# A change to a kernel

A Trainium2 kernel in Tile. Each change is traced through the code before it is run; then its result is given, and at the end why.

## The inputs

From the reference program:

~~~python
D_MODEL = 1024
BATCH = 1
SEQ = 256
DEPTH = 2
N_EVEN = (DEPTH + 1) // 2
N_ODD = DEPTH // 2
GROUP_WIDTH = D_MODEL // 2
RET_HEADS = 4
RET_HEAD_DIM = GROUP_WIDTH // RET_HEADS
RET_W = RET_HEADS * RET_HEAD_DIM
RET_THETA = 10000.0
DIFF_HEADS = 4
DIFF_HEAD_DIM = GROUP_WIDTH // (2 * DIFF_HEADS)
DIFF_V_DIM = 2 * DIFF_HEAD_DIM
DIFF_QK_W = 2 * DIFF_HEADS * DIFF_HEAD_DIM
DIFF_V_W = DIFF_HEADS * DIFF_V_DIM
ROPE_THETA = 500000.0
DIFF_ROT_DIM = DIFF_HEAD_DIM // 4
MLA_HEADS = 4
MLA_Q_RANK = 256
MLA_KV_RANK = 128
MLA_NOPE = 64
MLA_ROPE = 32
MLA_V = GROUP_WIDTH // MLA_HEADS
GLA_HEADS = 4
GLA_K_DIM = GROUP_WIDTH // 2 // GLA_HEADS
GLA_V_DIM = GROUP_WIDTH // GLA_HEADS
GLA_K_W = GLA_HEADS * GLA_K_DIM
GLA_V_W = GLA_HEADS * GLA_V_DIM
GLA_GATE_RANK = 16
GLA_TAU = 16.0
CHUNK = 64
Q_BLOCK = 128
N_GROUPS = 4
EXPERTS_PER_GROUP = 8
N_EXPERTS = N_GROUPS * EXPERTS_PER_GROUP
TOP_K_IN_GROUP = 2
D_EXPERT = 512
MOE_BLOCK = 128
ALPHA = (2.0 * DEPTH) ** 0.25
def setup_inputs(seed=0):
    out = dict(first_inputs(seed))
    for name, value in second_inputs(seed + 1).items():
        if name != "x":
            out[name + "_2"] = value
    return out
def setup_inputs(seed=0):
    import zlib
    import numpy as np
    out = dict(_drawn_inputs(seed))
    spreads = {}
    factors = {'ev_lk1': 6.237,
     'ev_lq2': 6.317,
     'ev_lk2': 2.933,
     'ev_subln': 8.0,
     'od_q_norm': 8.0,
     'od_w_uq': 3.669,
     'od_kv_norm': 8.0,
     'od_gla_w2_f': 4.565,
     'od_gla_w2_b': 4.024,
     'od_gla_norm': 8.0,
     'moe_b_grp': 8.0,
     'moe_b_exp': 8.0,
     'pool_scale_2': 8.0,
     'hgrn_norm_g_2': 8.0}
    for name, (base, spread) in spreads.items():
        noise = np.random.default_rng([zlib.crc32(name.encode()), seed]).standard_normal(out[name].shape)
        drawn = base * np.exp(spread * noise) if base else spread * noise
        out[name] = __import__('jax').numpy.asarray(drawn.astype(out[name].dtype))
    for name, factor in factors.items():
        out[name] = (out[name] * factor).astype(out[name].dtype)
    return out
~~~

## The kernel

This version passes the check below. Parts that the changes do not touch are left out, as marked.

~~~python
import math
from contextlib import ExitStack, contextmanager
import numpy as np
import concourse.bass as bass
import concourse.tile as tile
from concourse import mybir
F32 = mybir.dt.float32
F32R = mybir.dt.float32r
I32 = mybir.dt.int32
U32 = mybir.dt.uint32
AF = mybir.ActivationFunctionType
ALU = mybir.AluOpType
# ... lines 13 to 15 left out
P = 128
T = 256
D = 1024
KC = D // P
# ... lines 20 to 24 left out
EPS_RMS = 1e-6
# ... lines 26 to 28 left out
class Net:
    def __init__(self, tc, es, A, ring=6):
# ... lines 31 to 35 left out
        self.sb = pool("sb", 2)
# ... lines 37 to 45 left out
        self.turn, self.slots = 0, []
        self.pairs, self.late, self.ep = 0, [], None
    def constants(self):
# ... lines 49 to 51 left out
        self.zero = s[:, P + 1:].to_broadcast([P, P])
        nc.gpsimd.memset(s[:, P:P + 1].bitcast(F32), 1.0)
        self.sums = s[:, P:P + 1].to_broadcast([P, P]), s[:, :P]
        self.any = s[:, :P].unsqueeze(1).to_broadcast([P, 4, P])
# ... lines 56 to 70 left out
    def phase(self, slots=""):
        with ExitStack() as es:
            pool = lambda name, bufs: es.enter_context(self.tc.tile_pool(name=self.nm(name), bufs=bufs, reuse_waits="tile"))
            self.turn, self.slots = 0, []
            pools = lambda: (pool("p1", 1), pool("pb", 2), pool("p2", 1))
            if slots:
                more = pool("ring2", max(slots.count("m"), 1))
                xs, ms = ["xl", "xh"], [f"m{i}" for i in range(9)][::-1]
                self.slots = [{"r": (self.ring, "w"), "m": (more, "w"), "w": (self.wk, "wl"), "e": (self.ep, "e"), "h": (None, "h"), "n": (None, "n"), "f": (None, "f")}.get(c) or ((more, ms.pop()) if c == "o" else (self.sb, xs.pop())) for c in slots]
            self.p1, self.pb, self.p2 = pools()
            yield
        self.turn, self.slots = 0, []
    def nm(self, s):
        self.n += 1
        return f"{s}_{self.n}"
    def load(self, src):
        slots = self.slots or [(self.ring, "w")]
        pool, tag = slots[self.turn % len(slots)]
        self.turn += 1
# ... lines 90 to 122 left out
    def split(self, src, n=2048, late=False):
# ... lines 124 to 126 left out
        def part(eng, a, b):
            c = slice(a, b)
            r.append(eng.tensor_tensor(lo[:, c], src[:, c], hi[:, c].bitcast(F32), ALU.subtract))
        r = [nc.scalar.copy(hi[:, :n], src[:, :n])]
        if late:
            self.late += [lambda: part(nc.gpsimd, 0, n // 2), lambda: part(nc.vector, n // 2, n)]
        else:
            part(nc.vector, 0, n)
# ... lines 135 to 139 left out
    def finish(self, n):
        for _ in range(n):
# ... lines 142 to 153 left out
    def take(self, late=False):
        w = self.ready.pop(0)
        if not self.ready:
            self.prepare(late)
        return w
    def mm3(self, out, a, b, start, stop, **k):
        mm = self.nc.tensor.matmul
        mm(out, a[0], b[0], start=start, stop=False, **k)
        mm(out, a[0], b[1], start=False, stop=False, **k)
        mm(out, a[1], b[0], start=False, stop=stop, **k)
# ... lines 164 to 170 left out
    def new_xT(self):
        self.x2 = self.sb.tile([P, KC, 2, T], F32R, tag="x2", name=self.nm("x2"), bufs=1)
        return [self.x2[:, :, i] for i in range(2)]
    def x_halves(self):
        self.new_xT()
        t = self.x2.rearrange("p k i t -> p (k i t)").bitcast(F32)
# ... lines 177 to 186 left out
    def load_gain(self, i, eng=None):
        gain = [self.new_xf().rearrange("p a b -> p (a b)") for _ in range(2)]
# ... lines 189 to 197 left out
    def turned(self, out, src, j):
        self.nc.tensor.matmul(out, src, self.ident, is_transpose=True, start=j == 0, stop=False, skip_group_check=True)
# ... lines 200 to 203 left out
    def keep_busy(self, bank, n, any=None):
        bank = bank.rearrange("p a b -> p (a b)") if len(bank.shape) == 3 else bank
        for _ in range(n):
            self.nc.tensor.matmul(bank, self.zero, self.any if any is None else any, start=True, stop=True)
    def new_xf(self):
        return self.sb.tile([P, 4, P], F32, tag="xf", name=self.nm("xf"), bufs=4)
    def norm(self, acc, ln, parts, out=None, plan=None, order=QUARTERS, first=None, idle=0):
        nc, sm = self.nc, self.sm
        V, S, G = nc.vector, nc.scalar, nc.gpsimd
        z = [self.sb.tile([P, 2, 512], F32, tag="n", name=self.nm("n")) for _ in range(2)]
        gain, offset = ln if out is not None else (ln, self.offset[1])
        tile = lambda sh, name: sm.tile([P] + sh, F32, tag=name, name=self.nm(name))
        st, mv = ([tile(sh, n) for _ in range(2)] for sh, n in (([2, 6], "bn"), ([2], "mv")))
        rs = {}
        xf = [[None] * 2 for _ in range(2)]
# ... lines 219 to 231 left out
        def busy(blk, h, n):
            pts[blk, h] = self.bank([4, P])
            self.keep_busy(pts[blk, h], n)
        def turn(blk, h):
            if (blk, h) not in pts:
                pts[blk, h] = self.bank([4, P])
            for j in range(4):
                self.turned(pts[blk, h][:, j], z[blk][:, h, j * P:(j + 1) * P], j)
            nc.tensor.matmul(pts[blk, h], offset, self.pick[:, 4 * h:4 * h + 4].unsqueeze(2).to_broadcast([P, 4, P]),
                             start=False, stop=True, skip_group_check=True)
# ... lines 242 to 249 left out
        with self.tc.manual_schedule():
# ... lines 251 to 283 left out
            turn(0, 0)
            scaled(0, 1)
            turn(0, 1)
            if plan:
# ... lines 288 to 290 left out
                plan(xf, turn, whole)
# ... lines 292 to 306 left out
            turn(1, 0)
            turn(1, 1)
# ... lines 309 to 321 left out
    def ffn(self, pre, ln_i, out=None):
        with self.phase():
            nc = self.nc
            self.pairs = 1
            o0 = [t[:, 0:T].rearrange("p (g f) -> p g f", g=2) for t in self.pair()]
# ... lines 327 to 330 left out
            xf, (xh, _) = pre(first=first)
            x2 = self.x2
            self.take()
# ... lines 334 to 336 left out
            def do_down(c, hh, hl, pieces):
                if c % 2 == 0 and c not in down:
                    down[c] = self.take()
                dh, dl = down[c - c % 2]
                for blk, h in pieces:
                    s = slice((c % 2) * D + h * 512, (c % 2) * D + h * 512 + 512)
                    bs = slice(blk * P, (blk + 1) * P)
                    self.mm3(acc[blk][h], (hh[:, bs], hl[:, bs]), (dh[:, s], dl[:, s]), False, c == NFC - 1, skip_group_check=True)
# ... lines 345 to 347 left out
            def summed(h, bank):
                nc.vector.tensor_reduce(h, bank.rearrange("p i t -> p t i"), AX.X, ALU.add)
# ... lines 350 to 357 left out
            pair = lambda: [self.pb.tile([P, T], F32, tag=t, name=self.nm(t)) for t in ("sl", "h")]
            sl0, h0 = pair()
            for blk in range(2):
                bs = slice(blk * P, (blk + 1) * P)
# ... lines 362 to 364 left out
            for c in range(1, NFC):
                wh, wl = self.take()
                if c == NFC - 1:
                    down[NFC - KEPT] = self.take()
                sl, h = pair()
                for g, t in enumerate((sl, h)):
                    ps = self.ps.tile([P, 2, T], F32, tag="ps", name=self.nm("gu"))
                    for k in range(KC):
                        s = slice((g * KC + k) * P, (g * KC + k + 1) * P)
                        nc.tensor.matmul(ps, wh[:, s], x2[:, k], start=k == 0, stop=False, skip_group_check=True)
                        nc.tensor.matmul(ps[:, 0], wl[:, s], xh[:, k], start=False, stop=k == KC - 1, skip_group_check=True)
# ... lines 376 to 378 left out
                    if c == 1 and g == 0:
                        pt = self.bank([T])
# ... lines 381 to 389 left out
            down[NFC - 2] = self.take()
# ... lines 391 to 409 left out
    def router(self, w):
# ... lines 411 to 416 left out
        def logits(xf, blk, h):
            if blk == h == 0:
                bank = self.acc.tile([P, 512], F32, tag="a00", name=self.nm("pl"))
                b["pl"] = bank[:, 0:80].rearrange("p (b e) -> p b e", b=2)
                b["pr"] = bank[:, 80:176].rearrange("p (b e) -> p b e", b=3)
# ... lines 422 to 484 left out
    def turn_x(self, xf, blk, h):
        pt = self.bank([512])
# ... lines 487 to 489 left out
    def gather_mm(self, pg, S, xr, q, start, stop):
        per = pg.shape[1]
        for j in range(per):
            for i, v in enumerate(xr):
                for b in range(2):
                    self.nc.tensor.matmul(pg[:, j], v[:, b, q * per + j], S[:, b], start=start and j + i + b == 0,
                                          stop=stop and i == len(xr) - 1 and b == 1, skip_group_check=True)
# ... lines 497 to 503 left out
    def gather(self, S, n, xr, xg, q, s=0):
        pg = self.bank([512 // n, n])
        self.gather_mm(pg, S, xr, q, True, True)
        self.gather_out(pg[:, :, s:], xg[:, :, s:], q)
    def slot_map(self, S, gcol, h=None):
# ... lines 509 to 516 left out
        for i in range(n):
            ST = self.pb.tile([P, 2, P], F32R, tag="ST", name=self.nm("ST"), bufs=3)
            gs = self.pb.tile([P, 1], F32, tag="gs", name=self.nm("gs"), bufs=3)
            for o in range(n):
                src, dst = (slice(64 * k, 64 * k + 64) if n == 2 else slice(0, P) for k in (i, o))
# ... lines 522 to 527 left out
    def expert_in(self, pu, i, xg, ws):
        for half, w in enumerate(ws):
# ... lines 530 to 547 left out
    def expert_down(self, hT, wd, gs, plain=False):
        nc = self.nc
        py = self.ps.tile([P, 512], F32, tag="ps", name=self.nm("py"))
        for j, w in enumerate(wd):
# ... lines 552 to 561 left out
        for jj in range(2):
            r, o = (slice(64 * i, 64 * i + 64) for i in (jj, 1 - jj))
# ... lines 564 to 568 left out
    def combine(self, acc, ST, ys, which=QUARTERS):
        for b, j in which:
            self.nc.tensor.matmul(acc[b][j], ST[:, b], ys[j], start=False, stop=False, skip_group_check=True)
    def combine_last(self, acc, ST, y, b):
        for i, v in enumerate(y):
            for j in range(2):
                r = slice(64 * j, 64 * j + 64)
                self.nc.tensor.matmul(acc[b][j], ST[r, b], v[r], start=False, stop=i == 1, skip_group_check=True)
    def quarters(self, t):
        return [t[:, 512 * q:512 * q + 512] for q in range(4)]
    def load_tiles(self, src, tiles):
        n = len(tiles)
        for i, t in enumerate(tiles):
# ... lines 582 to 591 left out
    def parted_tiles(self, tag):
        if tag == "h":
            return [self.wk.tile([P, 2048], F32R, tag="wh", name=self.nm("w")).bitcast(F32)]
        if tag == "n":
            return [self.sb.tile([P, 2, 512], F32, tag="n", name=self.nm("w")).rearrange("p a b -> p (a b)") for _ in range(2)]
        return [self.new_xf().rearrange("p a b -> p (a b)") for _ in range(4)]
# ... lines 598 to 618 left out
    def _moe(self, pre, wg, wu, wd, ln_i):
# ... lines 620 to 623 left out
        self.turn = len(loaded)
        first = stream[0]
        del stream[:1 + self.turn]
        def fetch(n):
            for _ in range(min(n, len(stream))):
                if len(stream) <= 6 * (E - 9):
                    self.turn += next(i for i in range(len(self.slots)) if self.slots[(self.turn + i) % len(self.slots)][0])
                pool, tag = self.slots[self.turn % len(self.slots)]
                if pool:
                    loaded.append(self.quarters(self.load(stream.pop(0))))
                else:
                    self.turn += 1
                    loaded.append(self.load_tiles(stream.pop(0), self.parted_tiles(tag)))
        w = self.routes
        fetch(len(self.slots) - 3 - self.turn)
# ... lines 639 to 649 left out
        xr = [self.wk.tile([P, 2, KC, P], F32R, tag="wl", name=self.nm("xr")) for _ in range(2)]
        AC, V = nc.scalar, nc.vector
        b0 = {}
        def plan(xf, turn, whole):
            half = lambda t, h: t[:, :, 64 * h:64 * h + 64]
            def raw(blk, h):
                if h == 0:
                    x0.append(self.sb.tile([P, 2, 512], F32, tag="n", name=self.nm("x0")).rearrange("p a b -> p (a b)").rearrange("p (k f) -> p k f", k=KC))
# ... lines 658 to 663 left out
            for h in range(2):
                whole(0, h)
                logits(xf, 0, h)
                turn(1, h)
# ... lines 668 to 689 left out
            for g in range(2):
                pg = self.bank([4, 64])
                for k in range(4):
                    for b in range(2):
                        nc.tensor.matmul(pg[:, k], x0[b][:, 4 * g + k], S0[:, b], start=k + b == 0, stop=b == 1, skip_group_check=True)
# ... lines 695 to 701 left out
        def overflow():
            total = nc.values_load(nbi[0:1, 32:33], min_val=0, max_val=96)
            with tc.If(total > 0):
                ov = [self.sb.tile([P, 2, 512], F32, tag="n", name=self.nm("ov")) for _ in range(2)]
# ... lines 706 to 708 left out
                with tc.For_i(0, E, 1) as e:
                    n_e = nc.values_load(nbi[0:1, bass.ds(e, 1)], min_val=0, max_val=3)
                    with tc.For_i(0, n_e, 1) as b:
# ... lines 712 to 730 left out
                        pu = self.bank([2, 256])
                        for i, v in enumerate((vg, vu)):
# ... lines 733 to 735 left out
                        for i in range(2):
                            for j in range(2):
                                po = self.bank([512])
                                nc.tensor.matmul(po, ST[:, i], y[j], start=True, stop=True)
                                nc.vector.tensor_tensor(ov[i][:, j], ov[i][:, j], po, ALU.add)
                for i in range(2):
                    for j in range(2):
                        nc.tensor.matmul(acc[i][j], self.ident, ov[i][:, j], start=False, stop=False, skip_group_check=True)
# ... lines 744 to 749 left out
        for e in range(E):
            fetch(6 - len(loaded))
            ws = [loaded.pop(0) for _ in range(6)]
# ... lines 753 to 760 left out
            with tc.manual_schedule(engines={PE}):
                pu = self.bank([2, 256])
# ... lines 763 to 795 left out
    def pair(self):
        self.pairs = 1 - self.pairs
        return [self.acc.tile([P, 512], F32, tag=f"a{self.pairs}{h}", name=self.nm("pr")) for h in range(2)]
    def granule_tok(self, x, k0, outs, first, last, blks=(0, 1), w=None, **k):
        n = outs[0].shape[-1]
        wh, wl = w or self.take()
        for blk in blks:
            bs = slice(blk * P, (blk + 1) * P)
            for j in range(4):
                s = slice(j * n, (j + 1) * n)
                self.mm3(outs[blk], (x[0][:, k0 + j, bs], x[1][:, k0 + j, bs]), (wh[:, s], wl[:, s]),
                         first and j == 0, last and j == 3, **k)
    def granule_feat(self, x, k0, outs, first, last):
        wh, wl = self.take()
        for c in range(4):
            for j in range(4):
                s = slice(j * 512 + c * P, j * 512 + c * P + P)
                self.mm3(outs[c // 2][:, c % 2], (wh[:, s], wl[:, s]), (x[0][:, k0 + j], x[1][:, k0 + j]),
                         first and j == 0 and c % 2 == 0, last and j == 3, skip_group_check=True)
    def first_slab(self, pre, n=512, whole=False):
        self.pairs = 1
        o = [t[:, :n] for t in self.pair()]
# ... lines 818 to 823 left out
        for _ in range(1 + whole):
            self.take()
        return xf, x, o
    def rest_slab(self, x, o):
        self.granule_tok(x, 4, o, False, True)
    def slab(self, x, between=(), n=512, feat=False):
        o = [t[:, :n] for t in self.pair()]
        if feat:
            o = [t.rearrange("p (c t) -> p c t", c=2) for t in o]
        f = self.granule_feat if feat else self.granule_tok
        f(x, 0, o, True, False)
        for g in between:
            g()
        f(x, 4, o, False, True)
        return o
    def out_proj(self, mT, ks, acc, ends=None, late=True, both=False):
        skip = dict(skip_group_check=True)
        o = lambda h: [acc[0][h], acc[1][h]]
        if both:
            v = self.take()
            zero = lambda b: self.granule_tok(mT, 4 * ks, o(0), False, not ends, (b,), v, **skip)
        else:
            self.granule_tok(mT, 4 * ks, o(0), False, not ends, **skip)
        w = self.take(late and not ends)
        one = lambda b: self.granule_tok(mT, 4 * ks, o(1), False, not ends, (b,), w, **skip)
        if not ends and both:
            return [lambda b=b: (zero(b), one(b)) for b in range(2)]
# ... lines 851 to 854 left out
    def bank(self, shape):
        return self.ps.tile([P] + shape, F32, tag="ps", name=self.nm("ps"))
# ... lines 857 to 868 left out
    def mean_square_scale(self, z, heads, width, eps, center):
        nc, sm = self.nc, self.sm
        n = 2 * heads
        mv = sm.tile([P, n, 2], F32, tag="msv", name=self.nm("msv"))
        for blk in range(2):
            for h in range(heads):
                st = sm.tile([P, 6], F32, tag="mss", name=self.nm("mss"), bufs=4)
                nc.vector.bn_stats(st, z[blk][:, h * width:(h + 1) * width])
                nc.vector.bn_aggr(mv[:, blk * heads + h], st)
# ... lines 878 to 895 left out
    def transpose_p(self, p):
        nc = self.nc
        pt = self.bank([2, T])
# ... lines 899 to 904 left out
    def rope_tok(self, z, cs, heads, half, eng=None):
        eng = eng or self.nc.gpsimd
        t = self.pb.tile([P, 4, heads, half], F32, tag="rope", name=self.nm("rope"), bufs=1)
        for b in range(2):
            x1, x2 = z[:, b, :, 0:half], z[:, b, :, half:2 * half]
            c = cs[:, 0, b].unsqueeze(1).to_broadcast([P, heads, half])
            s = cs[:, 1, b].unsqueeze(1).to_broadcast([P, heads, half])
            t = self.pb.tile([P, 4, heads, half], F32, tag="rope", name=self.nm("rope"), bufs=1)
            for i, (u, v) in enumerate(((x1, c), (x2, s), (x2, c), (x1, s))):
                eng.tensor_tensor(t[:, i], u, v, ALU.mult)
            eng.tensor_tensor(x1, t[:, 0], t[:, 1], ALU.subtract)
            eng.tensor_tensor(x2, t[:, 2], t[:, 3], ALU.add)
# ... lines 917 to 920 left out
    def _mixer0(self, pre, ln_i, early=lambda t: None):
# ... lines 922 to 925 left out
        e = [self.shared_tile() for _ in range(2)]
# ... lines 927 to 937 left out
        decay = [new([2, T], "decay") for _ in range(4)]
# ... lines 939 to 943 left out
        def decays(last):
# ... lines 945 to 947 left out
            for h in range(4):
                t = pb.tile([P, 2, T], F32, tag="sme", name=self.nm("dtmp"), bufs=4)
                nc.gpsimd.tensor_scalar(t, dist[0], dec[:, h:h + 1], 0.0, ALU.mult, ALU.add)
                nc.vector.scalar_tensor_tensor(decay[h], dist[1], dec[:, 4 + h:5 + h], t, ALU.mult, ALU.add)
                nc.scalar.activation(decay[h], decay[h], AF.Exp)
# ... lines 953 to 969 left out
        def turn(z, zT):
            for h2 in range(2):
                pt = self.bank([2, T])
                for j in range(2):
                    for b in range(2):
                        h = 2 * h2 + j
                        nc.tensor.transpose(pt[:, j, b * P:(b + 1) * P], z[:, b, 2 * h:2 * h + 2].rearrange("p a d -> p (a d)"), self.ident)
                self.evac(zT[:, 2 * h2:2 * h2 + 2], pt, h2)
        od, ro = {}, {}
        pr, pT, rT = {}, {}, {}
        def scores(h):
            e, r = [], []
            for i in range(2):
                rows = slice(64 * i, 64 * i + 64)
                s = self.bank([2, T])
                for b in range(2):
                    nc.tensor.matmul(s[:, b], dT[0][rows, h, b * P:(b + 1) * P], dT[1][rows, h], start=True, stop=True)
                ei, ri = self.softmax_parts(s, 64.0 ** -0.5)
                e.append(ei)
                r.append(ri)
            nc.vector.tensor_scalar(r[1], r[1], nlam, None, ALU.mult)
            for b in range(2):
                nc.scalar.activation(e[0][:, b], e[0][:, b], AF.Copy, scale=r[0][:, b:b + 1])
                nc.vector.scalar_tensor_tensor(e[0][:, b], e[1][:, b], r[1][:, b:b + 1], e[0][:, b], ALU.mult, ALU.add)
            pr[h] = e[0]
        def turn_p(h):
            pT[h] = self.transpose_p(pr[h])
        def values(p, v, o, h):
            if not o:
                o[0] = pb.tile([P, 2, 512], F32, tag="dqk", name=self.nm("o"))
            po = self.bank([2, P])
# ... lines 1001 to 1004 left out
        def diff_norm():
            o = od[0]
            _, rs = self.mean_square_scale([o[:, 0], o[:, 1]], 4, P, EPS_RMS, False)
# ... lines 1008 to 1012 left out
        def rotary(i, o2):
            cb = rot[:, 0].unsqueeze(1).to_broadcast([P, 2, T])
            sb = rot[:, 1].unsqueeze(1).to_broadcast([P, 2, T])
            for c2 in range(2):
# ... lines 1017 to 1019 left out
                nc.vector.tensor_tensor(zz[0:64], zs[64:128], sb[64:128], ALU.mult)
                nc.vector.tensor_tensor(zz[64:128], zs[0:64], sb[0:64], ALU.mult)
                nc.vector.tensor_tensor(z, zs, cb, ALU.mult)
                nc.gpsimd.tensor_tensor(z, z, zz, ALU.add)
        def ret_scores(h):
            st = self.bank([2, T])
            for sb in range(2):
                nc.tensor.matmul(st[:, sb], kT[:, h, sb * P:(sb + 1) * P], qT[:, h], start=True, stop=True)
            rT[h] = pb.tile([P, 2, T], F32, tag="sme", name=self.nm("rpT"), bufs=4)
            nc.vector.scalar_tensor_tensor(rT[h], st, float(RET_SCALE), decay[h], ALU.mult, ALU.mult)
# ... lines 1030 to 1040 left out
        zk = dqk(self.slab(x, [lam, lambda: turn(zq, dT[0])]))
        o = self.slab(x, [lambda: turn(zk, dT[1])])
        last = by_token(dv, o, self.evac)[0]
        scores(0)
        o = self.slab(x, [lambda: scores(1), lambda: decays(last), lambda: turn_p(0)], feat=True)
        rotary(0, o)
        scores(2), turn_p(1), values(pT, dv, od, 0)
        early("eee")
        o = self.slab(x, [lambda: scores(3), lambda: values(pT, dv, od, 1)], feat=True)
        rotary(1, o)
        turn_p(2)
        o = self.slab(x, [lambda: turn_p(3), lambda: values(pT, dv, od, 2)])
# ... lines 1053 to 1056 left out
        o = self.slab(x, [lambda: values(rT, rv, ro, 0), lambda: ret_scores(2), lambda: values(rT, rv, ro, 1), lambda: ret_scores(3),
# ... lines 1058 to 1065 left out
        self.out_proj(mT, 1, acc, lambda b: self.put_T(ro[0][:, b], b, 0, mT))
        parts = self.out_proj(mT, 0, acc)
        return lambda **k: self.norm(acc, ln, parts, order=HALVES, idle=6, **k)
    def decay_consts(self, dirs):
        t = []
        for d in range(dirs):
            t.append(self.p1.tile([P, 512], F32, name=self.nm("cum")))
            self.nc.sync.dma_start(t[d], self.A["c_cum"][d])
        m = self.mask = self.p1.tile([P, 2, T], F32, name=self.nm("mask"))
        self.nc.sync.dma_start(m, self.A["c_mask"])
        return t, m.bitcast(U32)
    def decay_sums(self, g, cum, rev):
        out = []
        for b in range(2):
            ps = self.bank([3, P])
            o = 128 * (1 - b)
            self.nc.tensor.matmul(ps, g[b], cum[:, o:o + 384], start=True, stop=True)
            out.append((ps[:, 0:1], ps[:, 1:3]) if b == 0 else (ps[:, 1:2], ps[:, 0:3:2]))
        return out
    def decay_factors(self, g, cum, qT, kT, rev, scale, most, lim):
        nc, pb = self.nc, self.pb
        sums = self.decay_sums(g, cum, rev)
        mid = pb.tile([P, T], F32, tag="mid", name=self.nm("mid"))
        e = pb.tile([P, 4, T], F32, tag="dfe", name=self.nm("dfe"), bufs=1)
        for b in range(2):
            bs = slice(b * P, (b + 1) * P)
            m1, m23 = sums[b]
            nc.vector.tensor_scalar(mid[:, bs], m1[:, 0], float(lim), -float(lim), ALU.min, ALU.max)
            order = (2, 3) if b == 0 else (3, 2)
            for j in range(2):
                nc.scalar.activation(e[:, order[j], bs], m23[:, j], AF.Exp, scale=float(scale))
        nc.scalar.activation(e[:, 0], mid, AF.Exp, scale=float(scale))
        nc.scalar.activation(e[:, 1], mid, AF.Exp, scale=-float(scale))
        nc.vector.tensor_reduce(most, mid, AX.X, ALU.max, apply_absolute_value=True)
        f = pb.tile([P, 4, T], F32, tag="dff", name=self.nm("dff"))
        nc.vector.tensor_tensor(f[:, 0], e[:, 0], qT, ALU.mult)
        nc.vector.tensor_tensor(f[:, 1], e[:, 1], kT, ALU.mult)
        lo, hi = (qT, kT) if rev else (kT, qT)
        for j, n in ((2, 64), (3, 128)):
            v = lambda z: z.rearrange("p (m c i) -> p m c i", c=2, i=n)
# ... lines 1106 to 1118 stand in the diff
                far = slice(o, o + 64)
# ... lines 1120 to 1134 stand in the diff
        nc.vector.tensor_reduce(m, most, AX.X, ALU.max)
        pt = self.ps.tile([1, P], F32, tag="ps", name=self.nm("dop"))
        nc.tensor.transpose(pt, m, self.ident)
        m1 = sm.tile([1, 1], F32, tag="dom1", name=self.nm("dom1"))
        nc.vector.tensor_reduce(m1, pt, AX.X, ALU.max)
        mi = sm.tile([1, 1], I32, tag="domi", name=self.nm("domi"))
        nc.vector.tensor_scalar(mi, m1, float(lim) * 0.999, 64.0, ALU.is_ge, ALU.mult)
        return mi
    def decay_exact(self, n, g, cum, qT, kT, rev, scale, heads):
        nc, tc, pb = self.nc, self.tc, self.pb
        sums = self.decay_sums(g, cum, rev)
        C = pb.tile([P, T], F32, tag="dxc", name=self.nm("dxc"), bufs=1)
        for b in range(2):
            nc.vector.tensor_copy(C[:, b * P:(b + 1) * P], sums[b][0][:, 0])
        SF = []
        for _ in heads:
            SF.append(pb.tile([P, 2, T], F32, tag="sme", name=self.nm("sf"), bufs=4))
            nc.vector.memset(SF[-1], 0.0)
        blocks = lambda z: z.rearrange("p (n i) -> p n i", i=64)
        with tc.For_i(0, n, 1) as j:
            cj = self.sm.tile([P, 4, 1], F32, tag="dxj", name=self.nm("dxj"))
            kj = self.sm.tile([P, 4, 1], F32, tag="dxk", name=self.nm("dxk"))
            oh = self.sm.tile([P, 2], F32, tag="dxo", name=self.nm("dxo"))
            nc.vector.tensor_copy(cj, blocks(C)[:, :, bass.ds(j, 1)])
            nc.vector.tensor_copy(kj, blocks(kT)[:, :, bass.ds(j, 1)])
            nc.vector.tensor_copy(oh, self.ident.rearrange("p (c i) -> p c i", i=64)[:, :, bass.ds(j, 1)])
            w = pb.tile([P, T], F32, tag="dxw", name=self.nm("dxw"), bufs=1)
            nc.vector.tensor_tensor(blocks(w), blocks(C), cj.to_broadcast([P, 4, 64]), ALU.subtract)
            nc.vector.tensor_scalar(w, w, 0.0, None, ALU.min)
            nc.scalar.activation(w, w, AF.Exp, scale=float(scale))
            nc.vector.tensor_tensor(w, w, qT, ALU.mult)
            nc.vector.tensor_tensor(blocks(w), blocks(w), kj.to_broadcast([P, 4, 64]), ALU.mult)
            for (rows, _), sf in zip(heads, SF):
                ps = self.bank([T])
                nc.tensor.matmul(ps, self.ones[rows], w[rows], start=True, stop=True)
                for b in range(2):
                    for c in range(2):
                        s = slice(128 * b + 64 * c, 128 * b + 64 * c + 64)
                        nc.vector.scalar_tensor_tensor(sf[:, b, s], ps[:, s], oh[:, c:c + 1], sf[:, b, s], ALU.mult, ALU.add)
        mask = pb.tile([P, 2, T], F32, tag="sme", name=self.nm("maskx"), bufs=4)
        nc.vector.memset(mask, 0.0)
        for b in range(2):
            for c in range(2):
                p = slice(64 * c, 64 * c + 64)
                t = slice(128 * b + 64 * c, 128 * b + 64 * c + 64)
                if rev:
# ... lines 1181 to 1183 left out
        for (_, PT), sf in zip(heads, SF):
# ... lines 1185 to 1189 left out
    def _mixer1(self, pre, ln_i, early=lambda t: None):
# ... lines 1191 to 1194 left out
        zT = [p1.tile([96, 4, T], F32, name=self.nm("zT")) for _ in range(2)]
        e = self.shared_tile()
        lT = e[:, 0:3 * T].rearrange("p (k t) -> p k t", k=3)
        qt = e[:, 3 * T:6 * T].rearrange("p (b h d) -> p b h d", b=2, h=4)
# ... lines 1199 to 1218 left out
        kt = e[:, 896:1664].rearrange("p (b h d) -> p b h d", b=2, h=4)
# ... lines 1220 to 1223 left out
        def gates():
# ... lines 1225 to 1228 left out
            for b in range(2):
                pz = self.bank([512])
# ... lines 1231 to 1234 left out
        def latents():
            _, rq = self.mean_square_scale([c[:, b, 0:256] for b in range(2)], 1, 256, EPS_RMS, False)
            _, rk = self.mean_square_scale([c[:, b, 256:384] for b in range(2)], 1, 128, EPS_RMS, False)
            for b in range(2):
                for (s, r, w) in ((slice(0, 256), rq, qn), (slice(256, 384), rk, kvn)):
                    nc.vector.scalar_tensor_tensor(c[:, b, s], c[:, b, s], r[:, b:b + 1], w, ALU.mult, ALU.mult)
            self.rope_tok(kr, cs16, 1, 16)
        def turn_latents():
            for b in range(2):
                pt = self.bank([3, P])
# ... lines 1245 to 1247 left out
        def expand(b):
            bs = slice(b * P, (b + 1) * P)
            pq = self.bank([4, 96])
            for j in range(2):
                nc.tensor.matmul(pq, lT[:, j, bs], wuq[:, j], start=j == 0, stop=j == 1)
            self.evac(qt[:, b], pq, 0)
            for h2 in range(2):
                pk = self.bank([2, 192])
                nc.tensor.matmul(pk, lT[:, 2, bs], wukv[:, 384 * h2:384 * h2 + 384], start=True, stop=True)
                self.evac(kt[:, b, 2 * h2:2 * h2 + 2, 0:64], pk[:, :, 0:64], 0)
                self.evac(v[:, b, 2 * h2:2 * h2 + 2], pk[:, :, 64:192], h2, 1.0 / ALPHA)
            nc.gpsimd.tensor_copy(kt[:, b, :, 64:96], kr[:, b].to_broadcast([P, 4, 32]))
        def turn(i, z):
            for h2 in range(2):
                pt = self.bank([2, T])
                for j in range(2):
                    for b in range(2):
                        nc.tensor.transpose(pt[0:96, j, b * P:(b + 1) * P], z[:, b, 2 * h2 + j], self.ident)
                self.evac(zT[i][:, 2 * h2:2 * h2 + 2], pt[0:96], h2)
        pr, pT = {}, {}
        def scores(h):
            s = self.bank([2, T])
            for b in range(2):
                nc.tensor.matmul(s[:, b], zT[0][:, h, b * P:(b + 1) * P], zT[1][:, h], start=True, stop=True)
            e, r = self.softmax_parts(s, 96.0 ** -0.5)
            for b in range(2):
                nc.scalar.activation(e[:, b], e[:, b], AF.Copy, scale=r[:, b:b + 1])
            pr[h] = e
        def turn_p(h):
            pT[h] = self.transpose_p(pr[h])
        def values(h):
            po = self.bank([T])
            for kb in range(2):
                nc.tensor.matmul(po, v[:, kb, h], pT[h][:, kb], start=kb == 0, stop=kb == 1)
            nc.scalar.copy(mT[0][:, h], po)
            nc.vector.tensor_tensor(mT[1][:, h], po, mT[0][:, h].bitcast(F32), ALU.subtract)
        gT = p1.tile([P, 4, T], F32, name=self.nm("gT"))
        gvg = p2.tile([P, 2, 2, 512], F32, name=self.nm("gvg"))
        def turn_gqk(z):
            for j2 in range(2):
                pt = self.bank([2, T])
                for j in range(2):
                    for b in range(2):
                        k = 2 * j2 + j
                        nc.tensor.transpose(pt[:, j, b * P:(b + 1) * P], z[:, b, k * P:(k + 1) * P], self.ident)
                self.evac(gT[:, 2 * j2:2 * j2 + 2], pt, j2, 0.125 if j2 == 0 else 1.0)
        lim = 80.0 * 16.0
        most = p2.tile([P, 4], F32, name=self.nm("most"))
        args = lambda d, ch: ([g[:, b, 256 * d + 128 * ch:256 * d + 128 * ch + 128] for b in range(2)], cum[d], gT[:, ch], gT[:, 2 + ch], d == 1)
        fs = {}
        def factors(u):
            ch, d = u // 2, 1 - u % 2
# ... lines 1300 to 1307 stand in the diff
                    nc.vector.copy_predicated(PT[2 * ch + j], mask, F)
        o = self.slab(x, [gates, latents])
        gqk = self.sb.tile([P, 2, 512], F32, tag="n", name=self.nm("gqk"))
        for b in range(2):
            self.evac(gqk[:, b], o[b], b)
        turn_latents()
        o = self.slab(x, [lambda: turn_gqk(gqk), lambda: expand(0)])
        for b in range(2):
            self.evac(gvg[:, 0, b], o[b], b)
# ... lines 1317 to 1328 stand in the diff
        mi = self.decay_overflow(most, lim)
        scores(3), turn_p(2), values(1), decay(3)
        turn_p(3), values(2), values(3)
        self.prefetch()
        early("x")
        steps = nc.values_load(mi, min_val=0, max_val=64)
        with self.tc.If(steps > 0):
            for ch in range(2):
                for d in range(2):
                    self.decay_exact(steps, *args(d, ch), 1.0 / 16.0,
                                     [(slice(64 * j, 64 * j + 64), PT[2 * ch + j]) for j in range(2)])
        go = self.gated_heads(PT, gvg, False)
        ln = self.load_gain(ln_i, nc.scalar)
        self.out_proj(mT, 0, acc, lambda b: self.put_T(go[:, b], b, 4, mT))
        parts = self.out_proj(mT, 1, acc)
        return lambda **k: self.norm(acc, ln, parts, order=HALVES, idle=6, **k)
    def weighted_gate(self, g, z, w):
        for b in range(2):
            last = self.nc.scalar.activation(g[:, b], z[b], AF.Silu)
            v = g[:, b].rearrange("p (h d) -> p h d", h=4)
            self.nc.gpsimd.tensor_tensor(v, v, w.unsqueeze(1).to_broadcast([P, 4, P]), ALU.mult)
        return last
    def gated_heads(self, PT, vg, causal):
        nc, sm = self.nc, self.sm
        go = self.sb.tile([P, 2, 512], F32, tag="n", name=self.nm("go"))
        heads = [slice(h * P, (h + 1) * P) for h in range(4)]
        po = [self.bank([4, P]) for _ in range(2)]
        for b in range(2):
            n = b + 1 if causal else 2
            for h in range(4):
                for sb in range(n):
                    nc.tensor.matmul(po[b][:, h], PT[h][:, sb, b * P:(b + 1) * P], vg[:, 0, sb, heads[h]], start=sb == 0, stop=sb == n - 1)
        for b in range(2):
            mv = sm.tile([P, 4, 2], F32, tag="ghv", name=self.nm("ghv"))
            for h in range(4):
                st = sm.tile([P, 6], F32, tag="mss", name=self.nm("mss"), bufs=4)
                nc.vector.bn_stats(st, po[b][:, h])
                nc.vector.bn_aggr(mv[:, h], st)
            var = sm.tile([P, 4], F32, tag="ghr", name=self.nm("ghr"))
            nc.vector.tensor_tensor(var, mv[:, :, 0], mv[:, :, 0], ALU.mult)
            nc.vector.tensor_tensor(var, var, mv[:, :, 1], ALU.add)
            rs = self.root(var, EPS_RMS, 4)
            for h in range(4):
                nc.vector.scalar_tensor_tensor(go[:, b, heads[h]], po[b][:, h], rs[:, h:h + 1], vg[:, 1, b, heads[h]], ALU.mult, ALU.mult)
# ... lines 1373 to 1386 left out
    def _mixer2(self, pre, layer, ln_i):
# ... lines 1388 to 1416 left out
            nc.scalar.activation(lt, dd, AF.Abs)
            self.exp_ln(lt)
            nc.vector.scalar_tensor_tensor(lt, dd, 0.0, lt, ALU.min, ALU.subtract)
            ldiff = p1.tile([P, 4], F32, name=self.nm("ldiff"))
            nc.vector.tensor_tensor(ldiff, lt[:, 1], lt[:, 0], ALU.subtract)
        kT = p1.tile([P, 4, T], F32, name=self.nm("kT"))
        lf = p1.tile([P, 4, T], F32, name=self.nm("lf"))
        g = p1.tile([P, 2, 512], F32, name=self.nm("g"))
        def gates(o2):
            for c2 in range(2):
                hs = slice(2 * c2, 2 * c2 + 2)
                z, out = o2[c2], lf[:, hs]
                t = pb.tile([P, 2, T], F32, tag="sme", name=self.nm("lsf"), bufs=4)
                nc.scalar.activation(t, z, AF.Abs)
                self.exp_ln(t)
                nc.vector.scalar_tensor_tensor(kT[:, hs], z, 0.0, t, ALU.max, ALU.add)
                nc.vector.scalar_tensor_tensor(out, z, 0.0, t, ALU.min, ALU.subtract)
                if not layer:
                    nc.scalar.activation(kT[:, hs], kT[:, hs], AF.Exp, scale=-1.0)
                    continue
                for j in range(2):
                    h = 2 * c2 + j
                    nc.scalar.activation(kT[:, h], kT[:, h], AF.Exp, scale=-1.0, bias=lt[:, 1, h:h + 1])
                    nc.vector.tensor_scalar(out[:, j], out[:, j], ldiff[:, h:h + 1], None, ALU.add)
                nc.scalar.activation(t, out, AF.Abs)
                self.exp_ln(t)
                nc.vector.scalar_tensor_tensor(out, out, 0.0, t, ALU.max, ALU.add)
                for j in range(2):
                    h = 2 * c2 + j
                    nc.vector.tensor_scalar(out[:, j], out[:, j], lt[:, 0, h:h + 1], None, ALU.add)
        def turn_gates(b):
            pt = self.bank([512])
            for h in range(4):
                nc.tensor.transpose(pt[:, h * P:(h + 1) * P], lf[:, h, b * P:(b + 1) * P], self.ident)
            self.evac(g[:, b], pt, b)
        qT = p1.tile([P, 4, T], F32, name=self.nm("qT"))
        u = p1.tile([P, 2, 512], F32, name=self.nm("u"))
        most = p1.tile([P, 4], F32, name=self.nm("most"))
        args = lambda h: ([g[:, b, h * P:(h + 1) * P] for b in range(2)], cum[0], qT[:, h], kT[:, h], False)
        fs = {}
# ... lines 1457 to 1463 stand in the diff
            pp = self.bank([T])
            gs = slice(gi * P, (gi + 1) * P)
            nc.tensor.matmul(pp[:, 0:144], u[:, 0, gs], band[:, gi, 0:144], start=True, stop=False, skip_group_check=True)
            nc.tensor.matmul(pp[:, 128:256], u[:, 1, gs], band[:, gi, 144:272], start=False, stop=True, skip_group_check=True)
            pls[gi] = pb.tile([P, T], F32, tag="pl", name=self.nm("pl"))
            self.evac(pls[gi], pp, gi)
        def mapped(gi):
            py = self.bank([T])
            nc.tensor.matmul(py, pw[:, gi], pls[gi], start=True, stop=True)
            nc.scalar.activation(mT[0][:, gi], py, AF.Copy, scale=psc[:, gi:gi + 1])
            nc.vector.scalar_tensor_tensor(mT[1][:, gi], py, psc[:, gi:gi + 1], mT[0][:, gi].bitcast(F32), ALU.mult, ALU.subtract)
        gates(self.slab(x, feat=True))
        o = self.slab(x)
        for b in range(2):
            self.evac(gvg[:, 0, b], o[b], b)
        o2 = self.slab(x, feat=True)
        for c2 in range(2):
            self.evac(qT[:, 2 * c2:2 * c2 + 2], o2[c2], c2, P ** -0.5)
        turn_gates(0), turn_gates(1)
        factors(0)
        o = self.pair()
        steps = [[], [lambda: factors(1)], [lambda: decay(0), lambda: factors(2)], [lambda: decay(1), lambda: factors(3)]]
        for i in range(2):
            w = self.take()
            for b in range(2):
                for step in steps[2 * i + b]:
                    step()
                self.granule_tok(x, 4 * i, o, i == 0, i == 1, (b,), w)
        for b in range(2):
            self.evac(u[:, b], o[b], b)
        decay(2)
        mi = self.decay_overflow(most, lim)
        acc = self.accs()
        self.residual(acc, xf, QUARTERS[2:] + QUARTERS[:2] if self.pairs == 0 else QUARTERS)
        mT = [self.p2.tile([P, KC, T], F32R, name=self.nm("mT")) for _ in range(2)]
        means(0), means(1), decay(3), mapped(0), means(2), mapped(1), means(3), mapped(2), mapped(3)
        skip = dict(skip_group_check=True)
        self.granule_tok(mT, 0, [acc[0][0], acc[1][0]], False, False, **skip)
        self.prefetch()
        steps = nc.values_load(mi, min_val=0, max_val=64)
        with self.tc.If(steps > 0):
            for h in range(4):
                self.decay_exact(steps, *args(h), 1.0, [(slice(0, P), PT[h])])
        go = self.gated_heads(PT, gvg, True)
        ln = self.load_gain(ln_i, nc.scalar)
        w = self.take()
        self.prepare()
        for b in range(2):
            self.granule_tok(mT, 0, [acc[0][1], acc[1][1]], False, False, (b,), w, **skip)
# ... lines 1513 to 1515 left out
    def start(self, src):
        def pre(first):
            nc = self.nc
            xT = self.new_xT()
            x = [self.sb.tile([P, 2, 512], F32, tag="n", name=self.nm("x")) for _ in range(2)]
            xf = [[None] * 2 for _ in range(2)]
            pts = {}
            halves = [slice(0, 1024), slice(1024, 2048)]
            with self.tc.manual_schedule():
                def load_x(blk, h, eng=nc.sync):
                    eng.dma_start(x[blk][:, h], src[blk * P:(blk + 1) * P, h * 512:(h + 1) * 512])
                def turn(blk, h):
                    pt = pts[blk, h] = self.bank([4, P])
                    for j in range(4):
                        nc.tensor.transpose(pt[:, j], x[blk][:, h, j * P:(j + 1) * P], self.ident)
# ... lines 1531 to 1546 left out
                g = [self.seq.pop(0) for _ in range(2)]
                w = [self.ring.tile([P, 2048], F32, tag="w", name=self.nm("w")) for _ in range(2)]
# ... lines 1549 to 1556 left out
                for _ in range(2):
# ... lines 1558 to 1562 left out
                turn(0, 0)
                turn(1, 0)
                self.keep_busy(self.acc.tile([P, 512], F32, tag="a10", name=self.nm("kb")), 3, self.zero.unsqueeze(1).to_broadcast([P, 4, P]))
# ... lines 1566 to 1569 left out
                turn(0, 1)
                turn(1, 1)
# ... lines 1572 to 1575 left out
                for i, c in enumerate(halves):
# ... lines 1577 to 1611 left out
def pack_ffn(inp, l, k):
    c = np.ascontiguousarray
    g, u, d = (np.asarray(inp[f"ffn{k}_{n}_2"])[l] for n in ("gate", "up", "down"))
# ... lines 1615 to 1662 left out
def ln_rows(inp):
    a = {k: np.asarray(inp[k]) for k in ("ln1_g", "ln1_b", "ln2_g", "ln2_b", "ln_g_2", "ln_b_2")}
    rows = []
    for l in range(2):
        rows += [(a["ln1_g"][l], a["ln1_b"][l]), (a["ln2_g"][l], a["ln2_b"][l])]
    for l in range(2):
        rows += [(a["ln_g_2"][l, j], a["ln_b_2"][l, j]) for j in range(3)]
    return np.stack([np.stack(r) for r in rows])
# ... lines 1671 to 1751 left out
~~~

## The check

Each version is built for the chip and then run in the instruction-level simulator with its race detector on. The run must end, and the outputs must be finite and agree with the reference within bounds. A version can fail by a data race, a semaphore race, a deadlock, NaN or inf, wrong values, a read of memory that it has not written, or a refusal by the build. The simulator fills memory that was never written with NaN and refuses most reads of bytes that still belong to an earlier tile. Tile gives a tile its slot at its first write; tiles of one tag take their slots in the order in which the code first writes them, while other ready work may be reordered; a deadlock over slots is found when the kernel is built. The race detector takes semaphore waits and drains, with what follows from them, as order. Queue order serves between TensorE's matmuls and transposes, except in the row-tile case below; on another engine it does not order a compute instruction's write after an earlier compute instruction's read, whatever the distance. It also counts as data races, when nothing orders them, two engines on one PSUM bank and 32-partition quadrant, reads included; two matmuls from different row tiles of one tiling mode into one bank and quadrant; and two Pool instructions in which different Q7 cores both read or both write the same 16 partitions, the cores being counted from each operand's start partition. A wait on an engine's compute instruction covers its earlier compute instructions. Most reads of SBUF or PSUM bytes last written under another tensor's name are refused, padding included.

## Change 1, to the kernel above

~~~diff
--- before.py
+++ after.py
@@ -1106,13 +1106,14 @@
             for c, z in ((0, lo), (1, hi)):
                 nc.gpsimd.tensor_tensor(v(f[:, j])[:, :, c], v(e[:, j])[:, :, c], v(z)[:, :, c], ALU.mult)
         return f
-    def decay_scores(self, f, rows, rev):
-        mm = self.nc.tensor.matmul
-        F = self.bank([2, T])
-        q1, k1, x2, x3 = (f[rows, i] for i in range(4))
-        mm(F.rearrange("p a (c t) -> p (a c) t", t=P), self.zero, self.any, start=True, stop=False, skip_group_check=True)
-        def piece(part, sb, t, lhs, rhs):
-            mm(F[part, sb, t], lhs, rhs, start=False, stop=False, skip_group_check=True)
+    def decay_scores(self, f, heads, rev):
+        banks = [self.bank([2, T]) for _ in heads]
+        q, k, x2, x3 = range(4)
+        for F in banks:
+            self.nc.tensor.matmul(F.rearrange("p a (c t) -> p (a c) t", t=P), self.zero, self.any, start=True, stop=False, skip_group_check=True)
+        def piece(part, sb, lhs, s, rhs, t):
+            for rows, F in zip(heads, banks):
+                self.nc.tensor.matmul(F[part, sb, t], f[rows, lhs, s], f[rows, rhs, t], start=False, stop=False, skip_group_check=True)
         for b in range(2):
             for c in range(2):
                 o = 128 * b + 64 * c
@@ -1120,15 +1121,14 @@
                 for h in range(2):
                     s = slice(o + 32 * h, o + 32 * h + 32)
                     near = slice(o, o + 32) if rev else slice(o + 32, o + 64)
-                    piece(slice(64 * c + 32 * h, 64 * c + 32 * h + 32), b, far if (h == 1) == rev else near,
-                          k1[:, s], q1[:, far if (h == 1) == rev else near])
+                    piece(slice(64 * c + 32 * h, 64 * c + 32 * h + 32), b, k, s, q, far if (h == 1) == rev else near)
             h0, h1 = slice(128 * b, 128 * b + 64), slice(128 * b + 64, 128 * b + 128)
             s, t = (h1, h0) if rev else (h0, h1)
-            piece(slice(64, 128) if rev else slice(0, 64), b, t, x2[:, s], x2[:, t])
+            piece(slice(64, 128) if rev else slice(0, 64), b, x2, s, x2, t)
         b0, b1 = slice(0, 128), slice(128, 256)
         s, t = (b1, b0) if rev else (b0, b1)
-        piece(slice(0, 128), 1 if rev else 0, t, x3[:, s], x3[:, t])
-        return F
+        piece(slice(0, 128), 1 if rev else 0, x3, s, x3, t)
+        return banks
     def decay_overflow(self, most, lim):
         nc, sm = self.nc, self.sm
         m = sm.tile([P, 1], F32, tag="dom", name=self.nm("dom"))
@@ -1300,8 +1300,7 @@
             fs[u] = self.decay_factors(*args(d, ch), 1.0 / 16.0, most[:, u:u + 1], lim)
         def decay(u):
             ch, d = u // 2, 1 - u % 2
-            for j in range(2):
-                F = self.decay_scores(fs[u], slice(64 * j, 64 * j + 64), d == 1)
+            for j, F in enumerate(self.decay_scores(fs[u], [slice(64 * j, 64 * j + 64) for j in range(2)], d == 1)):
                 if d:
                     nc.scalar.copy(PT[2 * ch + j], F)
                 else:
@@ -1317,12 +1316,19 @@
         expand(1)
         self.rope_tok(qt[:, :, :, 64:96], cs16, 4, 16)
         PT = [p2.tile([P, 2, T], F32, tag=f"v{i}", name=self.nm("PT")) for i in range(4)]
-        o = self.slab(x, [lambda: factors(0), lambda: turn(0, qt), lambda: turn(1, kt)])
+        o = self.pair()
+        steps = [[lambda: factors(0)], [lambda: turn(0, qt), lambda: turn(1, kt), lambda: scores(0)],
+                 [lambda: decay(0), lambda: factors(1)], [lambda: scores(1), lambda: turn_p(0)]]
+        for i in range(2):
+            w = self.take()
+            for b in range(2):
+                self.granule_tok(x, 4 * i, o, i == 0, i == 1, (b,), w)
+                for step in steps[2 * i + b]:
+                    step()
         early("ee")
         self.weighted_gate(gvg[:, 1], o, gn)
         mT = self.new_mT()
-        scores(0), decay(0), factors(1)
-        scores(1), turn_p(0), decay(1), factors(2)
+        decay(1), factors(2)
         acc = self.accs()
         self.residual(acc, xf)
         scores(2), turn_p(1), values(0), decay(2), factors(3)
@@ -1457,7 +1463,7 @@
         def factors(h):
             fs[h] = self.decay_factors(*args(h), 1.0, most[:, h:h + 1], lim)
         def decay(h):
-            F = self.decay_scores(fs[h], slice(0, P), False)
+            F, = self.decay_scores(fs[h], [slice(0, P)], False)
             nc.vector.copy_predicated(PT[h], mask, F)
         pls = {}
         def means(gi):
~~~

### Trace

**Step 1. The hunks.**
- Hunk 1: `decay_scores` takes a list `heads` and allocates one `self.bank([2, T])` (pool `ps`, tag "ps") per head. It zeroes each bank, and `piece` issues one matmul per head, slicing `f[rows, lhs, s]` and `f[rows, rhs, t]`.
- Hunk 2: the three `piece` calls take the new argument order; the function returns `banks`.
- Hunk 3: `_mixer1.decay(u)` makes one call with rows 0:64 and 64:128, then evacuates both banks into `PT[2*ch+j]`.
- Hunk 4: the third slab is unrolled by hand (`pair`, `take`, `granule_tok` per block). `scores(0)`, `decay(0)`, `factors(1)`, `scores(1)` and `turn_p(0)` move inside it. Tags touched include a1x, "ps", "dff", "dfe", "mid", "sme".
- Hunk 5: `_mixer2.decay` passes `[slice(0, P)]` and unpacks one bank.

**Step 2. Do the operands still match?** The new signature is `piece(part, sb, lhs, s, rhs, t)` with q,k,x2,x3 = 0,1,2,3, the same indices as the old `q1, k1, x2, x3 = (f[rows, i] ...)`.
- First call: lhs = `f[rows,1,s]` = k1[:, s], rhs = `f[rows,0,t]` = q1[:, t], and the output column slice is the same t.
- b=0, c=0, h=0, rev=True: s=0:32; (h==1)==rev is False, so t=near=0:32. The output is `F[0:32,0,0:32]`.
- b=1, c=1, h=1, rev=False: o=192, s=224:256, t=near=224:256. The output is `F[96:128,1,224:256]`.
- The x2 and x3 calls read `f[rows,2,s]`, `f[rows,2,t]` and `f[rows,3,s]`, `f[rows,3,t]`, as before.

Every operand equals the old one, so the arithmetic is unchanged.

**Step 3. Accumulation bits.** Each bank is [128, 2·256] fp32 = 2048 bytes per partition, one whole bank. The zero matmul has `start=True` and writes all 128 partitions and all 512 columns. The Trainium skill, "PSUM — Partial Sum Buffer", states that a first matmul clears bits only in the bank holding its output, then sets them where it writes. Zeroing bank 1 therefore leaves bank 0's bits set, and every `start=False` piece adds onto zero. Both banks end with their old contents.

**Step 4. Do matmuls from different row tiles meet in one bank and quadrant?** The TensorE sequence in `decay(u)` is Z0, Z1 (K=128, full rows), then pairs of matmuls. Head 0 (rows 0:64) writes `banks[0]` and head 1 (rows 64:128) writes `banks[1]`, 11 pairs in all (8+2+1).
- The `zip(heads, banks)` line fixes the pairing. `banks[0]` receives only row tile 0 and `banks[1]` only row tile 64. Both tiles are live at once under one tag, so they hold two slots and two banks.
- Z0 and Z1 use all 128 rows, a different tiling mode from the K=64 pieces, so the rule on row tiles of one mode does not pair them. Queue order serves.
- Slot reuse: a "ps" slot last written from row tile 0 may next be written from row tile 64. Between the two lie the evacuation (`nc.scalar.copy` or `copy_predicated`), the release of the slot, and the K=128 zero matmul, which is the new tile's first write and waits for that release. That wait orders them.

No conflict of this kind follows.

**Step 5. Evacuations.** For u=0, d=1, ScalarE copies `banks[0]` into PT[0] and `banks[1]` into PT[1]. For u=1, d=0, VectorE runs `copy_predicated(PT[2*ch+j], mask, F)` onto the same tiles. Each bank has one reading engine, and the read depends on the last piece written to it. Head-1 matmuls still running during the copy of `banks[0]` write another bank. `decay(0)` still precedes `decay(1)`, so PT is written in full before the predicated copy. PT is allocated above the new loop.

**Step 6. Can two live "ps" tiles deadlock?** The number of slots in `ps` is set in lines left out. The printed code bounds it from below. `gated_heads` allocates `po = [self.bank([4, P]) for _ in range(2)]`, and `decay_sums` returns two banks together. With four `acc` tags (a00, a01, a10, a11) out of 8 banks, at most four remain. Z0 and Z1 need the slots of earlier "ps" tiles. For `decay(0)` the latest of these tiles are those of `turn(1, kt)` and `scores(0)`, whose readers (`evac`, `softmax_parts`) depend only on matmuls traced earlier. With two or more slots both zero matmuls obtain one, and no piece waits on a later tile.

**Step 7. The unrolled slab.** The old `slab` ran `pair`, granule k0=0 (take, both blocks), the between steps, then granule k0=4 (take, both blocks). The new loop runs:
- i=0: `take`; b=0 writes o[0] with k0=0 and start at j=0; `factors(0)`; b=1 writes o[1] with start; then the turns and `scores(0)`.
- i=1: `take`; b=0 writes o[0] with k0=4 and stop at j=3; `decay(0)`, `factors(1)`; b=1 writes o[1] with stop; then `scores(1)`, `turn_p(0)`.

There are two `take` calls and one `pair`, as before, and n = 512. o[0] and o[1] are `acc` banks apart from "ps", so the interleaved `start=True` matmuls do not clear their bits. `wh, wl = w or self.take()` uses the passed pair.

Does the weight tile stay live too long? `take` calls `prepare` when `ready` empties, before any matmul on w is traced, in both versions. The moved steps as printed use no weight tag. `prepare` is left out.

**Step 8. Who writes what the moved steps read?**
- `factors(0)` reads g, cum and gT, written by `gates` and `turn_gqk` in earlier slabs.
- `scores(0)` reads zT[0] and zT[1], written by the two turns just before it in the same list.
- `decay(0)` reads fs[0], from step list 0. `turn_p(0)` reads pr[0], from list 1.

The moved steps now precede `early("ee")`, `weighted_gate` and `new_mT`. As printed they read neither gvg nor mT. `early("ee")` reuses tag "e", which holds lT, qt and perhaps kt. Their last printed readers are `turn(0, qt)` and `turn(1, kt)`, which still come before it.

**Step 9. SBUF tag order.** The relative order factors(0), scores(0), decay(0), factors(1), scores(1), turn_p(0), decay(1), factors(2) is the old one.
- "dff" has 2 slots. fs[2] takes the slot of fs[0], which `decay(0)` releases earlier.
- "dfe" (bufs=1) is consumed inside each `decay_factors`.
- No SBUF tag, `bufs` or tile shape changes, so SBUF use does not grow.
- On ScalarE the `Silu` of `weighted_gate` now follows more `Exp` work, which changes only the table loads.

**Step 10. `_mixer2`.** With one head, `banks` has length 1, `F, =` unpacks it, and the matmul sequence is identical to the old one.

**Step 11. Weighing.** No step reached a fault. The riskiest new access is the alternation of K=64 matmuls from row tiles 0 and 64 on TensorE. It is closed by `banks = [self.bank([2, T]) for _ in heads]` with `zip(heads, banks)`, which gives each row tile its own bank. The remaining doubt lies in unprinted helpers (`prepare`, `softmax_parts`, the size of `ps`). The version is expected to pass.

Verdict before the run: it passes the check (chance of passing: 85 in 100).

### Result

The version passed the check. It also gave the right result on a Trainium2 chip.

## Why change 1 passed

A near version read memory that it had not written, or went out of bounds:

~~~text
RuntimeError: Attempt to read data for psum tensor ps_1006_5378 (id: 256) accessed memory that's potentially conflicting with
  - ps_976_5244 (line 856, 
~~~

From that version to this one:

~~~diff
--- before.py
+++ after.py
@@ -1110,7 +1110,9 @@
         banks = [self.bank([2, T]) for _ in heads]
         q, k, x2, x3 = range(4)
-        def piece(part, sb, lhs, s, rhs, t, start=False):
+        for F in banks:
+            self.nc.tensor.matmul(F.rearrange("p a (c t) -> p (a c) t", t=P), self.zero, self.any, start=True, stop=False, skip_group_check=True)
+        def piece(part, sb, lhs, s, rhs, t):
             for rows, F in zip(heads, banks):
-                self.nc.tensor.matmul(F[part, sb, t], f[rows, lhs, s], f[rows, rhs, t], start=start, stop=False, skip_group_check=True)
+                self.nc.tensor.matmul(F[part, sb, t], f[rows, lhs, s], f[rows, rhs, t], start=False, stop=False, skip_group_check=True)
         for b in range(2):
             for c in range(2):
@@ -1120,5 +1122,5 @@
                     s = slice(o + 32 * h, o + 32 * h + 32)
                     near = slice(o, o + 32) if rev else slice(o + 32, o + 64)
-                    piece(slice(64 * c + 32 * h, 64 * c + 32 * h + 32), b, k, s, q, far if (h == 1) == rev else near, b == 0)
+                    piece(slice(64 * c + 32 * h, 64 * c + 32 * h + 32), b, k, s, q, far if (h == 1) == rev else near)
             h0, h1 = slice(128 * b, 128 * b + 64), slice(128 * b + 64, 128 * b + 128)
             s, t = (h1, h0) if rev else (h0, h1)
~~~

The change holds because each bank in `banks` is written in full under its own name before it is read in full. The evacuations, `nc.scalar.copy(PT[2 * ch + j], F)` and `copy_predicated(PT[2 * ch + j], mask, F)`, take all of F, 128 × 512 elements.

The 11 pieces cover less. With `rev` true they write 32 × (32+64+96+128) = 10240 elements in each half, plus 128 × 128 from `x3`: 36864 of 65536. `F[:, 0, 128:256]` gets no piece.

The line that fills the rest is `for F in banks:` with `matmul(..., self.zero, self.any, start=True, ...)`. The version before the change had the same matmul for its single bank, and the change repeats it per head.

The near version dropped that loop and set `start` on the `b == 0` pieces. The Trainium skill, "PSUM — Partial Sum Buffer", states that a first matmul clears written-bits, not data. The 28672 gaps therefore stayed bytes of an earlier tile.

The deciding rule is the check's: most reads of SBUF or PSUM bytes last written under another tensor's name are refused. The message shows this, with `ps_1006_5378` read against `ps_976_5244`. The part of it printed here names no instruction; the reader is likely one of these evacuations. The near version on a chip: not run.

The trace in hindsight. Steps 3 and 4 decided it. Step 3 found that the zero matmul writes all 128 partitions and 512 columns, but used that only for accumulation bits. It did not count the 28672 elements that no piece writes, which is the exposure the near version shows. Step 11 ranked row tiles as the main risk instead.

Step 8 is false on one name: "g, cum and gT, written by `gates` and `turn_gqk`". The "cum" tiles are loaded by `dma_start` in `decay_consts`.

Steps 6, 7 and 8 rested on left-out lines: the slot count of `ps`, `softmax_parts`, `prepare`, `early`. The pass settles those doubts: no slot deadlock, no race reported.

To carry over. When a change rewrites how partial matmuls fill a PSUM tile that is then read whole, count the elements the pieces write against the elements the reader takes. `start=True` clears written-bits but writes only its own output, so the gaps need a covering write under the tile's own name.
